# A change to a kernel

A Trainium2 kernel in raw Bass. Each change is traced through the code before it is run; then its result is given, and at the end why.

## The inputs

From the reference program:

~~~python
D_MODEL = 1024
BATCH = 1
SEQ = 256
DEPTH = 2
HEAD_DIM = 64
MIX_WIDTH = D_MODEL
MOBA_HEADS = 6
MLSTM_HEADS = 4
SWA_Q_HEADS = 6
SWA_KV_HEADS = 2
MOBA_WIDTH = MOBA_HEADS * HEAD_DIM
MLSTM_WIDTH = MLSTM_HEADS * HEAD_DIM
SWA_Q_WIDTH = SWA_Q_HEADS * HEAD_DIM
SWA_KV_WIDTH = SWA_KV_HEADS * HEAD_DIM
MOBA_BLOCK = 256
MOBA_TOPK = 3
MOBA_Q_CHUNK = 64
MLSTM_CHUNK = 64
CONV_WIDTH = 4
SWA_WINDOW = 128
ROPE_THETA = 10000.0
D_FF = 4 * D_MODEL
NORM_EPS = 1e-6
IN_SPLITS = (MOBA_WIDTH, MOBA_WIDTH, MOBA_WIDTH, SWA_Q_WIDTH, SWA_KV_WIDTH, SWA_KV_WIDTH, 2 * MLSTM_WIDTH, MLSTM_WIDTH, MLSTM_WIDTH, MLSTM_HEADS, MLSTM_HEADS)
IN_WIDTH = sum(IN_SPLITS)
GRID_W = 64
NA_HEADS = 8
NA_HEAD_DIM = 64
NA_WIN_ROWS = 8
NA_WIN_COLS = 16
NA_QCOL_BLOCK = NA_WIN_COLS
NA_KCOL_BLOCK = 2 * NA_WIN_COLS
SW_HEADS = 8
SW_KV_HEADS = 2
SW_HEAD_DIM = 64
SW_WINDOW = 128
SW_BLOCK = 128
REL_BUCKETS = 32
REL_MAX_DIST = 128
D_FF_2 = 2816
N_BRANCHES = 2
EPS = 1e-6
NEG = -1e30
def setup_inputs(seed=0):
    out = dict(first_inputs(seed))
    for name, value in second_inputs(seed + 1).items():
        if name != "x":
            out[name + "_2"] = value
    return out
def setup_inputs(seed=0):
    import zlib
    import numpy as np
    out = dict(_drawn_inputs(seed))
    spreads = {}
    factors = {'conv_b': 4.1,
     'igate_b': 8.0,
     'mlstm_norm': 4.509,
     'moba_q_norm': 8.0,
     'moba_k_norm': 8.0,
     'swa_q_norm': 8.0,
     'swa_k_norm': 8.0,
     'swa_sinks': 3.648,
     'ffn1_norm_2': 4.041,
     'mix_norm_2': 4.414,
     'b_gate_2': 8.0,
     'na_q_norm_2': 8.0,
     'na_k_norm_2': 8.0,
     'na_rpb_2': 8.0,
     'sw_q_norm_2': 8.0,
     'sw_k_norm_2': 8.0,
     'sw_sink_2': 8.0,
     't5_rel_table_2': 8.0,
     'ffn2_norm_2': 4.126}
    for name, (base, spread) in spreads.items():
        noise = np.random.default_rng([zlib.crc32(name.encode()), seed]).standard_normal(out[name].shape)
        drawn = base * np.exp(spread * noise) if base else spread * noise
        out[name] = __import__('jax').numpy.asarray(drawn.astype(out[name].dtype))
    for name, factor in factors.items():
        out[name] = (out[name] * factor).astype(out[name].dtype)
    return out
~~~

## The kernel

This version passes the check below. Parts that the changes do not touch are left out, as marked.

~~~python
from contextlib import ExitStack
import numpy as np
import concourse.bass as bass
from concourse import mybir
from concourse.alu_op_type import AluOpType as ALU
F32 = mybir.dt.float32
F32R = mybir.dt.float32r
ACT = mybir.ActivationFunctionType
X = mybir.AxisListType.X
P = 128
S = 256
T = S // P
D = 1024
DC = D // P
# ... lines 15 to 19 left out
FF1 = 4 * D
MOBA, LSTM, SWA, SWA_KV = 6, 4, 6, 2
# ... lines 22 to 33 left out
NA, SW, SW_KV = 8, 8, 2
NA_ROWS, NA_COLS = 8, 16
RPB_H, RPB_W = 2 * NA_ROWS - 1, 2 * NA_COLS - 1
WINDOW2 = 128
BUCKETS, MAX_DIST = 32, 128
FF2 = 2816
NAW, SWQW, SWKVW = NA * HD, SW * HD, SW_KV * HD
# ... lines 41 to 44 left out
ZVS = ZKS + SWKVW
ZG = ZVS + SWKVW
REL = 2 * S
# ... lines 48 to 51 left out
RAW, RING = 3, 4
PROBS = 4
TAIL = 3
AHEAD = 3
GROUP = 512
C_LN1, C_LN2, C_CONV, C_CONVB, C_IB, C_FB, C1 = 0, 8, 16, 32, 36, 37, 38
# ... lines 58 to 71 left out
OUT_ORDER = [0, 1, 2, 5, 6, 7, 3, 4]
def plan1():
    plan = []
# ... lines 75 to 81 left out
    plan = []
# ... lines 83 to 96 left out
PLAN1, PLAN2 = plan1(), plan2()
SLABS1, SLABS2 = len(PLAN1) // 2, len(PLAN2) // 2
USES1 = [len(range(s, SLABS1, RAW)) for s in range(RAW)]
USES2 = [len(range(s, SLABS2, RAW)) for s in range(RAW)]
class Book:
    def __init__(self):
        self.unit = 0
        self.made = 0
        self.fills = {}
        self.release = {}
        self.turns = 0
        self.marks = {}
    def fill(self, bank, released_by=None):
        n = self.fills[bank] = self.fills.get(bank, 0) + 1
        before = self.release.get(bank)
# ... lines 112 to 114 left out
        self.marks[name] = self.marks.get(name, 0) + n
        return self.marks[name]
def build(nc, a, out):
    ctx = ExitStack()
    with ctx:
# ... lines 120 to 126 left out
        def sem(name):
            return ctx.enter_context(nc.semaphore(name))
        x = sb("x_res", [P, T, D])
        work = sb("work", [P, 2048])
        a_hi = sb("a_hi", [P, DC, S], F32R)
        a_lo = sb("a_lo", [P, DC, S], F32R)
# ... lines 133 to 136 left out
        h_hi = sb("h_hi", [P, FF1 // P, S], F32R)
        h_lo = sb("h_lo", [P, FF1 // P, S], F32R)
# ... lines 139 to 142 left out
        ident = sb("ident", [P, P])
# ... lines 144 to 150 left out
        pcol = sb("pcol", [P, C1])
# ... lines 152 to 184 left out
        z2 = over("z2", [P, T, IN2])
# ... lines 186 to 215 left out
        acc = [ctx.enter_context(nc.psum_tensor(f"acc{i}", [P, GROUP], F32)) for i in range(4)]
        sc = [ctx.enter_context(nc.psum_tensor(f"sc{i}", [P, GROUP], F32)) for i in range(2)]
        tp = [ctx.enter_context(nc.psum_tensor(f"tp{i}", [P, GROUP], F32)) for i in range(2)]
        const_in = sem("const_in")
        x_in = sem("x_in")
        t5_dram = nc.dram_tensor("t5_by_distance", [SW, REL], F32).ap()
# ... lines 222 to 249 left out
        tp_full = [s["tp_full0"], s["tp_full1"]]
# ... lines 251 to 253 left out
        def wait(eng, what):
            if what is not None:
                eng.wait_ge(what[0], what[1])
# ... lines 257 to 259 left out
        def act_split(act, b, l, plan, slabs1, uses, to):
            while b.made < min(to, len(plan)):
                u = b.made
                name, chunks, c0, w = plan[u]
                n = len(chunks) * w
                j, slot = u // 2, (u // 2) % RAW
                if u % 2 == 0:
                    base = slabs1[slot]
                    act.wait_ge(slab_in[slot], (l * uses[slot] + base + j // RAW + 1) * 16)
                if u >= RING:
                    act.wait_ge(s["units_used"], u - RING + 1)
                nc.scalar.activation(w_hi[u % RING][:, 0:n], raw[slot][:, (u % 2) * HALF:(u % 2) * HALF + n],
                                     ACT.Copy).then_inc(s["unit_hi"], 1)
                b.made += 1
        def dve_split(dve, b, plan, to):
            while b.made < min(to, len(plan)):
                u = b.made
                name, chunks, c0, w = plan[u]
                n = len(chunks) * w
                slot = (u // 2) % RAW
                dve.wait_ge(s["unit_hi"], u + 1)
                nc.vector.tensor_tensor(w_lo[u % RING][:, 0:n], raw[slot][:, (u % 2) * HALF:(u % 2) * HALF + n],
                                        w_hi[u % RING][:, 0:n].bitcast(F32), ALU.subtract).then_inc(s["unit_lo"], 1)
                b.made += 1
                if u % 2:
                    dve.wait_ge(s["unit_lo"], u + 1)
                    dve.sem_inc(slab_free, 1)
        def products(b, plan, u, hi, lo, banks, first, last, shift, only=None):
            name, chunks, c0, w = plan[u]
            cols = min(w, GROUP)
            for i, c in enumerate(chunks):
                for t in range(T):
                    for n in range(w // cols):
# ... lines 293 to 300 left out
                        nc.tensor.matmul(o_, xh, wl, start=False, stop=False)
                        mm = nc.tensor.matmul(o_, xl, wh, start=False, stop=last and i == len(chunks) - 1)
# ... lines 303 to 309 stand in the diff
            to = [acc[i] for i in banks]
            tail = min(TAIL if len(banks) == 4 else 1, n_units)
            for n in range(n_units):
                if need is not None:
                    wait(pe, need(n))
                pe.wait_ge(s["unit_lo"], b.unit + n + 1)
                if n < n_units - tail:
                    products(b, plan, b.unit + n, hi, lo, to, n == 0, False, shift).then_inc(s["units_used"], 1)
            if tail == 1:
# ... lines 319 to 324 stand in the diff
                            mm.then_inc(s["units_used"], 1)
            b.unit += n_units
            for i in banks[:-1]:
                b.mark(f"acc_full{i}")
        def stream_done(b, banks, n_units):
            b.unit += n_units
            return [(acc_full[i], b.mark(f"acc_full{i}")) for i in banks[:-1]] + [(s["units_used"], b.unit)]
        def turn_fills(b):
            for f in range(DC // 2):
                b.turns += 1
                q = b.mark("tp") - 1
                bank = q % 2
# ... lines 337 to 371 stand in the diff
                ins = nc.scalar.activation(work[:, t * D:(t + 1) * D], x[:, t, :], ACT.Square,
# ... lines 373 to 375 left out
        def dve_norm(dve, b):
            n = b.mark("norm")
            dve.wait_ge(s["ssx_ready"], n)
            nc.vector.tensor_scalar(ms2[:, :], ss2[:, :], 1.0 / D, EPS, ALU.mult, ALU.add).then_inc(s["msx_ready"], 1)
# ... lines 380 to 382 left out
        def pool_norm(pool, b):
            n = b.mark("norm")
# ... lines 385 to 399 stand in the diff
        def layer_end(eng, name, b):
# ... lines 401 to 410 left out
        def _(sp):
# ... lines 412 to 440 left out
            with sp.Fori(0, DEPTH) as l:
                with sp.Fori(0, whole) as i:
                    for k in range(RAW):
                        src = a["slabs2"][bass.ds(l * SLABS2 + i * RAW + k, 1)].rearrange("o p n -> (o p) n")
                        sp.wait_ge(slab_free, l * SLABS2 + i * RAW + (done + k + 1 - RAW))
                        sp.dma_start(raw[k][:, :], src).then_inc(slab_in[k], 16)
                for k in range(SLABS2 - RAW * whole):
                    src = a["slabs2"][bass.ds(l * SLABS2 + (RAW * whole + k), 1)].rearrange("o p n -> (o p) n")
                    sp.wait_ge(slab_free, l * SLABS2 + (done + RAW * whole + k + 1 - RAW))
                    sp.dma_start(raw[k][:, :], src).then_inc(slab_in[k], 16)
                sp.wait_ge(slab_free, l * SLABS2 + (done + SLABS2))
                sp.sem_inc(streamed, 1)
# ... lines 453 to 467 stand in the diff
                for f in range(2):
                    bank, n, before = conv_fill(b)
                    wait(pe, before)
# ... lines 471 to 475 left out
                    mm.then_inc(tp_full[bank], 1)
# ... lines 477 to 506 left out
            def chunk_ready(n):
                if n == lstm_first:
                    pe.wait_ge(s["y_ready"], 1)
                    wait(pe, before)
                    for i in range(2):
                        for t in range(T):
                            mm = nc.tensor.transpose(tp[bank][:, i * S + t * P:i * S + (t + 1) * P],
# ... lines 514 to 529 stand in the diff
            pe_stream(pe, b, PLAN1, FF1 // P, h_hi, h_lo, range(4), released_x(b),
                      lambda n: (s["hid_lo"], n // 2 + 1) if n % 2 == 0 else None)
            b.mark("x_new", 4)
            pe.wait_ge(s["units_used"], b.unit)
# ... lines 534 to 579 left out
        HEADS1 = []
# ... lines 581 to 588 left out
        HEADS2 = []
# ... lines 590 to 653 left out
            def turn(i):
                bank, k, before = fills[i]["tp"]
                pe.wait_ge(s["prob_ready"], i + 1)
                wait(pe, before)
                blocks = 4 if full else 3
                src = prob[i % PROBS]
                for j in range(blocks):
                    frm = (j % 2) * 2 + j // 2 if full else j
                    mm = nc.tensor.transpose(tp[bank][:, j * P:(j + 1) * P], src[:, frm * P:(frm + 1) * P],
                                             ident[:, :])
                mm.then_inc(tp_full[bank], 1)
# ... lines 665 to 771 left out
        def act_heads(act, b, heads, split):
            fills = head_fills(b, heads)
            full = heads is HEADS2
            n = len(heads)
            tiles = [slice(0, S), slice(S, 2 * S)] if full else [slice(0, P), slice(P, 3 * P)]
            used = 2 * S if full else 3 * P
            probT = probT2 if full else probT1
            def exps(i):
                h, p = heads[i], i % PROBS
                if h["kind"] == "lstm":
                    act.wait_ge(s["d_seen"], h["h"] + 1)
                    for t in range(T):
                        m = gcol[:, t, 0, h["h"]:h["h"] + 1]
                        ins = nc.scalar.activation(prob[p][:, tiles[t]], prob[p][:, tiles[t]], ACT.Exp, bias=m,
                                                   scale=-1.0)
                    ins.then_inc(s["exp_done"], 1)
                    return
                soft = sum(g["kind"] != "lstm" for g in heads[:i + 1])
                act.wait_ge(s["score_seen"], soft)
                if h["sink"] is not None:
                    sk = sinks(heads)[:, h["sink"]:h["sink"] + 1]
                    nc.scalar.activation(esink[:, p, :], nmx[:, p, :], ACT.Exp, bias=sk)
                for t in range(T):
                    ins = nc.scalar.activation(prob[p][:, tiles[t]], prob[p][:, tiles[t]], ACT.Exp, scale=-1.0,
                                               bias=nmx[:, p, t:t + 1], accum_out=esum[:, p, t:t + 1])
                ins.then_inc(s["exp_done"], 1)
            def copy(i):
                bank, k, _ = fills[i]["tp"]
                act.wait_ge(tp_full[bank], k)
                nc.scalar.copy(probT[:, (i % 2) * GROUP:(i % 2) * GROUP + used], tp[bank][:, 0:used]).then_inc(s["probT_ready"], 1)
            def pair(i):
                h = heads[i]
                if h["kind"] == "lstm" or h["half"] == 0:
                    return
                bank, k, _ = fills[i]["o"]
                act.wait_ge(acc_full[bank], k)
                nc.scalar.activation(a_hi[:, h["chunk"], :], acc[bank][:, 0:S], ACT.Copy).then_inc(s["pair_hi"], 1)
            for i in range(n + 5):
                if n <= i < n + RING:
                    split(b.unit + i - n + 1)
                if i < n:
                    exps(i)
                if 3 <= i < n + 3:
                    copy(i - 3)
                if i >= 5:
                    pair(i - 5)
# ... lines 818 to 834 left out
        def act_layer1(act, l):
            b = Book()
# ... lines 837 to 846 stand in the diff
                if g == CONV_AFTER + 1:
                    for f in range(2):
                        bank, k, _ = conv_fill(b)
                        act.wait_ge(tp_full[bank], k)
# ... lines 851 to 857 stand in the diff
                for t in range(T):
                    wait(act, full[t])
                    nc.scalar.activation(z1[:, t, c0:c0 + w], acc[2 * (g % 2) + t][:, 0:w], ACT.Identity,
                                         scale=rstd[:, t:t + 1]).then_inc(s["z_act"], 1)
# ... lines 862 to 870 left out
            for f in range(5):
                bank, k, _ = heads_fill(b)
                act.wait_ge(tp_full[bank], k)
                copy_heads(hT1, kz1, f, 3, tp[bank], 2).then_inc(s["heads_t"], 1)
# ... lines 875 to 879 left out
            ins.then_inc(s["silu_conv"], 1)
# ... lines 881 to 902 stand in the diff
                if g >= 2:
                    act.wait_ge(s["act_ready"], g - 1)
                for t in range(T):
                    wait(act, full[t])
                    ins = nc.scalar.activation(act_out[g % 2][:, t, :], acc[2 * (g % 2) + t][:, 0:w], ACT.Relu,
                                               scale=rstd[:, t:t + 1])
                ins.then_inc(s["relu_out"], 1)
# ... lines 910 to 929 stand in the diff
                    gain = prow[:, 0:4 * HD].rearrange("p (y d) -> p y d", d=HD)
                    for t in range(T):
                        nc.vector.tensor_tensor(rope_gc[:, t], rope_c[:, t], gain, ALU.mult)
# ... lines 933 to 939 left out
                if g == QK_GROUP + 1:
                    dve.wait_ge(s["z_act"], 2 * (QK_GROUP + 1))
                    dve.wait_ge(s["tables_ready"], 1)
                    for h0, nh, y in TYPES1:
                        for t in range(T):
                            ins = nc.vector.tensor_tensor(by_head(qk[:, :, :])[:, t, h0:h0 + nh, :],
# ... lines 946 to 952 stand in the diff
                    tick(dve, b, dve_chain, nc.vector.tensor_reduce(ssq[:, 0:m].rearrange("p (t h) -> p t h", t=T),
                                                                    by_head(sq1[:, :, :]), X, ALU.add))
# ... lines 955 to 959 left out
            dve.wait_ge(tp_full[bank], k)
# ... lines 961 to 996 left out
            nc.vector.scalar_tensor_tensor(out=g_row[:, 1, :], in0=g_cum[:, :], scalar=-1.0, in1=g_m[:, :],
                                           op0=ALU.mult, op1=ALU.subtract).then_inc(s["gate_rows"], 1)
            for f in range(5):
                heads_fill(b)
            bank, k, _ = gcol_fill(b)
# ... lines 1002 to 1008 stand in the diff
                                                                   in1=den[:, :, :], op0=ALU.mult, op1=ALU.max))
            tick(dve, b, dve_chain, nc.vector.tensor_tensor(dabs[:, :, :], dabs[:, :, :], floor[:, :, :], ALU.max))
            tick(dve, b, dve_chain, nc.vector.reciprocal(drec[:, :, :], dabs[:, :, :]))
            dve.wait_ge(s["units_used"], b.unit)
            dve.wait_ge(acc_full[2], b.marks["acc_full2"])
            m = T * LSTM
            nc.vector.tensor_tensor(lstm_h[:, :, :].rearrange("p t (h d) -> p (t h) d", d=HD),
                                    acc[2][:, :].rearrange("p (m d) -> p m d", d=HD),
                                    drec[:, :, :].rearrange("p t h -> p (t h)").unsqueeze(2).broadcast_to([P, m, HD]),
                                    ALU.mult).then_inc(s["lstm_seen"], 1)
# ... lines 1019 to 1022 left out
            tick(dve, b, dve_chain, nc.vector.tensor_tensor(lstm_q[:, :, :], lstm_h[:, :, :], lstm_h[:, :, :], ALU.mult))
            tick(dve, b, dve_chain, nc.vector.tensor_reduce(ssq[:, 0:m].rearrange("p (t h) -> p t h", t=T),
# ... lines 1025 to 1051 stand in the diff
                nc.vector.tensor_tensor(r, r, r, ALU.mult).then_inc(s["act_ready"], 1)
                b.mark("act_ready")
# ... lines 1054 to 1061 stand in the diff
            b = Book()
            pool_norm(pool, b)
# ... lines 1064 to 1083 left out
        def pool_end(pool):
            pool.wait_ge(layer_done, 3)
            pool.sem_clear(range(min(nums), max(nums) + 1))
# ... lines 1087 to 1112 stand in the diff
                act_split(act, b, l, PLAN2, base, USES2, b.unit + n + AHEAD)
                full = stream_done(b, (0, 1), n)
# ... lines 1115 to 1119 left out
                for t in range(T):
                    wait(act, full[t])
                    ins = nc.scalar.activation(silu_out[:, t, 0:w], acc[t][:, 0:w], ACT.Silu, scale=rstd[:, t:t + 1])
                ins.then_inc(s["silu_done"], 1)
                if g:
                    act_hidden(act, b, g - 1, FG2[g - 1][1])
# ... lines 1126 to 1139 stand in the diff
                dve_split(dve, b, PLAN2, b.unit + n + AHEAD)
                stream_done(b, (0, 1), n)
                if g:
                    dve_hidden(dve, b, g - 1, FG2[g - 1][1])
                dve_split(dve, b, PLAN2, b.unit + n + AHEAD)
                full = stream_done(b, (2, 3), n)
                dve.wait_ge(s["silu_done"], b.mark("silu"))
                if g == 0:
                    dve.wait_ge(s["rstd_ready"], rn)
                for t in range(T):
                    wait(dve, full[t])
                    ins = nc.vector.scalar_tensor_tensor(out=act_out[g % 2][:, t, 0:w], in0=acc[2 + t][:, 0:w],
                                                         scalar=rstd[:, t:t + 1], in1=silu_out[:, t, 0:w],
# ... lines 1153 to 1160 stand in the diff
        def z2_released(g):
            if g < PLAIN2:
# ... lines 1163 to 1180 stand in the diff
                for f in range(7):
                    bank, n, before = heads_fill(b)
                    wait(pe, before)
                    for i, c in enumerate(TILES2[2 * f:2 * f + 2]):
                        for t in range(T):
                            mm = nc.tensor.transpose(tp[bank][:, i * S + t * P:i * S + (t + 1) * P],
# ... lines 1187 to 1202 stand in the diff
            b = Book()
# ... lines 1204 to 1216 stand in the diff
                n = len(by_columns("", D, c0, w))
                if g == HEADS_AFTER + 1:
                    for f in range(7):
                        bank, k, _ = heads_fill(b)
                        m = len(TILES2[2 * f:2 * f + 2])
                        act.wait_ge(tp_full[bank], k)
                        copy_heads(hT2, kz2, f, 4, tp[bank], m).then_inc(s["heads_t"], 1)
# ... lines 1224 to 1227 left out
                if g < PLAIN2:
                    wait(act, full[0])
                    nc.scalar.activation(z2[:, 0, c0:c0 + w], acc[2 * (g % 2)][:, 0:w], ACT.Identity,
                                         scale=rstd[:, 0:1]).then_inc(s["z_act"], 1)
                if g == PLAIN2 - 1:
                    act.wait_ge(s["z_act"], PLAIN2)
                    act.wait_ge(s["z_dve"], PLAIN2)
                    for h0, c1, m in RUNS2:
                        ins = nc.scalar.activation(sq2[:, :, h0 * HD:(h0 + m) * HD], z2[:, :, c1:c1 + m * HD],
# ... lines 1237 to 1251 stand in the diff
            layer_end(act, "act", b)
        def dve_layer2(dve, l):
            b = Book()
# ... lines 1255 to 1263 stand in the diff
            for g, (c0, w) in enumerate(IN2_GROUPS):
                n = len(by_columns("", D, c0, w))
                dve_split(dve, b, PLAN2, b.unit + n + AHEAD)
                full = stream_done(b, (2 * (g % 2), 2 * (g % 2) + 1), n)
# ... lines 1268 to 1293 left out
                if g == PLAIN2 + 1:
                    dve.wait_ge(s["rsh_ready"], 1)
                    for h0, c1, m in RUNS2:
                        zz = by_head(z2[:, :, c1:c1 + m * HD])
# ... lines 1298 to 1303 stand in the diff
                            ins = nc.vector.tensor_tensor(zz, zz, gain2[:, y:y + 1, :].broadcast_to([P, m, HD]),
                                                          ALU.mult)
                    ins.then_inc(s["normed"], 1)
            for f in range(7):
# ... lines 1308 to 1318 stand in the diff
                        c = ZG + (i // 2) * D + n * GROUP
                        to = work[:, t * D + n * GROUP:t * D + (n + 1) * GROUP] if i == 0 else act_out[0][:, t, :]
                        ins = nc.vector.tensor_tensor(to, acc[i + t][:, :], z2[:, t, c:c + GROUP], ALU.mult)
                    ins.then_inc(s[done], 1)
                dve.wait_ge(s["sw_out"], n + 1)
# ... lines 1324 to 1333 stand in the diff
            b = Book()
# ... lines 1335 to 1395 left out
    scale = np.array([-HD ** -0.5, 1, -HD ** -0.5, 1], f)
# ... lines 1397 to 1464 left out
~~~

## The check

Each version is built for the chip and then run in the instruction-level simulator with its race detector on. The run must end, and the outputs must be finite and agree with the reference within bounds. A version can fail by a data race, a semaphore race, a deadlock, NaN or inf, wrong values, a read of memory that it has not written, or a refusal by the build. The simulator fills memory that was never written with NaN and refuses most reads of bytes that still belong to an earlier tile. The race detector takes semaphore waits and drains, with what follows from them, as order. Queue order serves between TensorE's matmuls and transposes, except in the row-tile case below; on another engine it does not order a compute instruction's write after an earlier compute instruction's read, whatever the distance. It also counts as data races, when nothing orders them, two engines on one PSUM bank and 32-partition quadrant, reads included; two matmuls from different row tiles of one tiling mode into one bank and quadrant; and two Pool instructions in which different Q7 cores both read or both write the same 16 partitions, the cores being counted from each operand's start partition. A wait on an engine's compute instruction covers its earlier compute instructions. Most reads of SBUF or PSUM bytes last written under another tensor's name are refused, padding included.

## Change 1, to the kernel above

~~~diff
--- before.py
+++ after.py
@@ -303,7 +303,7 @@
                         if last and i == len(chunks) - 1 and bank != len(banks) - 1:
                             mm.then_inc(acc_full[acc.index(banks[bank])], 1)
             return mm
-        def pe_stream(pe, b, plan, n_units, hi, lo, banks, released_by, need=None, shift=0):
+        def pe_stream(pe, b, plan, n_units, hi, lo, banks, released_by, need=None, shift=0, late=None):
             for k, i in enumerate(banks):
                 _, before = b.fill(("acc", i), released_by[k])
                 wait(pe, before)
@@ -319,6 +319,8 @@
                 products(b, plan, b.unit + n, hi, lo, to, n == 0, True, shift).then_inc(s["units_used"], 1)
             else:
                 for bank in range(len(banks)):
+                    if bank == len(banks) - 1 and late is not None:
+                        late()
                     for n in range(n_units - tail, n_units):
                         mm = products(b, plan, b.unit + n, hi, lo, to, n == 0, n == n_units - 1, shift, bank)
                         if bank == len(banks) - 1:
@@ -337,35 +339,72 @@
                 n, before = b.fill(("tp", bank), (s["turn_lo"], b.turns))
                 yield f, bank, n, before, b.turns
         def pe_turn(pe, b, src, need):
-            for f, bank, n, before, k in turn_fills(b):
-                wait(pe, need(f))
-                wait(pe, before)
-                for i in range(2):
-                    for t in range(T):
+            fills = list(turn_fills(b))
+            def do(n):
+                for f, bank, _, before, k in fills[:n]:
+                    wait(pe, need(f))
+                    wait(pe, before)
+                    for i in range(2):
+                        for t in range(T):
+                            c = 2 * f + i
+                            mm = nc.tensor.transpose(tp[bank][:, i * S + t * P:i * S + (t + 1) * P],
+                                                     src(t, c), ident[:, :])
+                    mm.then_inc(tp_full[bank], 1)
+                del fills[:n]
+            return do
+        def turned(b, turn, per=2, last=None):
+            last = b.turns if last is None else last
+            def need(n):
+                if n in (3 - per, 4 - per):
+                    turn(1)
+                return (s["turn_lo"], last - 3 + n * per // 2)
+            return need
+        def act_turn(act, b, gain):
+            fills = list(turn_fills(b))
+            def do(n):
+                for f, bank, k, _, _ in fills[:n]:
+                    act.wait_ge(tp_full[bank], k)
+                    for i in range(2):
                         c = 2 * f + i
-                        mm = nc.tensor.transpose(tp[bank][:, i * S + t * P:i * S + (t + 1) * P],
-                                                 src(t, c), ident[:, :])
-                mm.then_inc(tp_full[bank], 1)
-        def turned(b):
-            return lambda n: (s["turn_lo"], b.turns - 3 + n)
-        def act_turn(act, b, gain):
-            for f, bank, n, before, k in turn_fills(b):
-                act.wait_ge(tp_full[bank], n)
-                for i in range(2):
-                    c = 2 * f + i
-                    g = 1.0 if gain is None else pcol[:, gain + c:gain + c + 1]
-                    ins = nc.scalar.activation(a_hi[:, c, :], tp[bank][:, i * S:(i + 1) * S], ACT.Identity, scale=g)
-                ins.then_inc(s["turn_hi"], 1)
+                        g = 1.0 if gain is None else pcol[:, gain + c:gain + c + 1]
+                        ins = nc.scalar.activation(a_hi[:, c, :], tp[bank][:, i * S:(i + 1) * S], ACT.Identity,
+                                                   scale=g)
+                    ins.then_inc(s["turn_hi"], 1)
+                del fills[:n]
+            return do
         def dve_turn(dve, b, gain):
-            for f, bank, n, before, k in turn_fills(b):
-                dve.wait_ge(s["turn_hi"], k)
-                for i in range(2):
-                    c = 2 * f + i
-                    g = 1.0 if gain is None else pcol[:, gain + c:gain + c + 1]
-                    ins = nc.vector.scalar_tensor_tensor(out=a_lo[:, c, :], in0=tp[bank][:, i * S:(i + 1) * S],
-                                                         scalar=g, in1=a_hi[:, c, :].bitcast(F32),
-                                                         op0=ALU.mult, op1=ALU.subtract)
-                ins.then_inc(s["turn_lo"], 1)
+            fills = list(turn_fills(b))
+            def do(n):
+                for f, bank, _, _, k in fills[:n]:
+                    dve.wait_ge(s["turn_hi"], k)
+                    for i in range(2):
+                        c = 2 * f + i
+                        g = 1.0 if gain is None else pcol[:, gain + c:gain + c + 1]
+                        ins = nc.vector.scalar_tensor_tensor(out=a_lo[:, c, :], in0=tp[bank][:, i * S:(i + 1) * S],
+                                                             scalar=g, in1=a_hi[:, c, :].bitcast(F32),
+                                                             op0=ALU.mult, op1=ALU.subtract)
+                    ins.then_inc(s["turn_lo"], 1)
+                del fills[:n]
+            return do
+        def act_next(b, split, turn):
+            split(b.unit + 1)
+            turn(2)
+            split(b.unit + 2)
+            turn(1)
+            split(b.unit + 3)
+            turn(1)
+        def dve_next(b, split, add, turn):
+            split(b.unit + 1)
+            if add is not None:
+                add(3)
+            turn(1)
+            if add is not None:
+                add(1)
+            turn(1)
+            split(b.unit + 2)
+            turn(1)
+            split(b.unit + 3)
+            turn(1)
         def act_norm(act, b, need):
             wait(act, need)
             for t in range(T):
@@ -385,15 +424,17 @@
             pool.wait_ge(s["msx_ready"], n)
             nc.gpsimd.tensor_tensor(rstd[:, :], ms2[:, :], half[:, 0:T], ALU.pow).then_inc(s["rstd_ready"], 1)
         def dve_add_x(dve, b, scale, n_units):
-            full = stream_done(b, range(4), n_units)
-            for n in range(2):
-                for t in range(T):
-                    i = n * T + t
-                    wait(dve, full[i])
+            banks = list(enumerate(stream_done(b, range(4), n_units)))
+            def do(k):
+                for i, full in banks[:k]:
+                    wait(dve, full)
+                    n, t = i // T, i % T
                     xs = x[:, t, n * GROUP:(n + 1) * GROUP]
                     nc.vector.scalar_tensor_tensor(out=xs, in0=acc[i][:, :], scalar=scale, in1=xs, op0=ALU.mult,
                                                    op1=ALU.add).then_inc(s["x_new"], 1)
                     b.mark("x_new")
+                del banks[:k]
+            return do
         def released_x(b):
             m = b.marks.get("x_new", 0)
             return [(s["x_new"], m + 1 + i) for i in range(4)]
@@ -453,15 +494,21 @@
             sp.wait_ge(x_final, 1)
             sp.dma_start(out.rearrange("o (t p) d -> p (o t) d", p=P), x[:, :, :]).then_inc(stored, 16)
             sp.wait_ge(stored, 16)
+        def x_need(b, to_come=0):
+            k = b.marks.get("x_new", 0) + to_come
+            return lambda f: (s["x_new"], k - 2 + 2 * (f // 2))
+        def x_chunk(t, c):
+            return x[:, t, c * P:(c + 1) * P]
         QK_GROUP = (QK1 * HD - 1) // GROUP
         CONV_AFTER = (ZXF + LSTM - 1) // GROUP + 1
         def pe_layer1(pe):
             b = Book()
-            pe_turn(pe, b, lambda t, c: x[:, t, c * P:(c + 1) * P], lambda f: None)
+            turn = pe_turn(pe, b, x_chunk, lambda f: None)
+            turn(2)
             for g, (c0, w) in enumerate(groups(IN1)):
                 pe_stream(pe, b, PLAN1, len(by_columns("", D, c0, w)), a_hi, a_lo,
                           [2 * (g % 2), 2 * (g % 2) + 1], [(s["z_act"], 2 * g + 1), (s["z_act"], 2 * g + 2)],
-                          turned(b) if g == 0 else None)
+                          turned(b, turn) if g == 0 else None)
                 if g != CONV_AFTER:
                     continue
                 pe.wait_ge(s["z_act"], 2 * CONV_AFTER)
@@ -514,16 +561,16 @@
                                                      lstm_h[:, t, i * P:(i + 1) * P], ident[:, :])
                     mm.then_inc(tp_full[bank], 1)
                 return (s["pair_lo"], min(n, lstm_first) + 1)
-            pe_stream(pe, b, PLAN1, DC, a_hi, a_lo, range(4), released_x(b), chunk_ready)
+            b_x = released_x(b)
+            turn = pe_turn(pe, b, x_chunk, x_need(b, 4))
+            pe_stream(pe, b, PLAN1, DC, a_hi, a_lo, range(4), b_x, chunk_ready, late=lambda: turn(1))
+            turn(1)
             b.mark("x_new", 4)
-            xn = b.marks["x_new"]
-            pe_turn(pe, b, lambda t, c: x[:, t, c * P:(c + 1) * P],
-                    lambda f: (s["x_new"], xn - 2 + 2 * (f // 2)))
             gs = groups(FF1)
             for g, (c0, w) in enumerate(gs):
                 pe_stream(pe, b, PLAN1, len(by_columns("", D, c0, w)), a_hi, a_lo,
                           [2 * (g % 2), 2 * (g % 2) + 1], [(s["relu_out"], g + 1)] * 2,
-                          turned(b) if g == 0 else None)
+                          turned(b, turn) if g == 0 else None)
                 if g:
                     pe_hidden(pe, b, g - 1, gs[g - 1][1])
             pe_hidden(pe, b, len(gs) - 1, gs[-1][1])
@@ -837,10 +884,10 @@
             act.dma_start(prow[:, 0:R1], a["prow1"][bass.ds(l, 1)].rearrange("o p n -> (o p) n")
                           .broadcast_to([P, R1])).then_inc(s["rows_in"], 16)
             zero = [0] * RAW
-            act_split(act, b, l, PLAN1, zero, USES1, 2)
+            def split(to):
+                act_split(act, b, l, PLAN1, zero, USES1, to)
             act.wait_ge(s["cols_ready"], 1)
-            act_turn(act, b, C_LN1)
-            act_split(act, b, l, PLAN1, zero, USES1, AHEAD)
+            act_next(b, split, act_turn(act, b, C_LN1))
             act_norm(act, b, None)
             for g, (c0, w) in enumerate(groups(IN1)):
                 n = len(by_columns("", D, c0, w))
@@ -851,7 +898,7 @@
                         nc.scalar.copy(xT[:, 2 * f:2 * f + 2, :], tp[bank][:, :].rearrange("p (c s) -> p c s", s=S))\
                             .then_inc(s["conv_seen"], 1)
                     gate_fill(b)
-                act_split(act, b, l, PLAN1, zero, USES1, b.unit + n + AHEAD)
+                split(b.unit + n + AHEAD)
                 full = stream_done(b, (2 * (g % 2), 2 * (g % 2) + 1), n)
                 if g == 0:
                     act.wait_ge(s["rstd_ready"], 1)
@@ -881,22 +928,21 @@
             gcol_fill(b)
             act.wait_ge(s["gcol_ready"], 1)
             nc.scalar.activation(floor[:, :, :], gcol[:, :, 1, :], ACT.Exp).then_inc(s["floor_ready"], 1)
-            act_heads(act, b, HEADS1, lambda to: act_split(act, b, l, PLAN1, zero, USES1, to))
-            act_split(act, b, l, PLAN1, zero, USES1, b.unit + OUT_ORDER.index(3) + AHEAD)
+            act_heads(act, b, HEADS1, split)
+            split(b.unit + OUT_ORDER.index(3) + AHEAD)
             bank, n, _, k = y_fill(b)
             act.wait_ge(tp_full[bank], n)
             nc.scalar.activation(a_hi[:, 3:5, :], tp[bank][:, :].rearrange("p (c s) -> p c s", s=S), ACT.Copy)\
                 .then_inc(s["pair_hi"], 1)
-            act_split(act, b, l, PLAN1, zero, USES1, b.unit + DC + AHEAD)
+            split(b.unit + DC)
             stream_done(b, range(4), DC)
             b.mark("x_new", 4)
-            act_turn(act, b, C_LN2)
+            act_next(b, split, act_turn(act, b, C_LN2))
             act_norm(act, b, (s["x_new"], b.marks["x_new"]))
-            act_split(act, b, l, PLAN1, zero, USES1, b.unit + RING)
             gs = groups(FF1)
             for g, (c0, w) in enumerate(gs):
                 n = len(by_columns("", D, c0, w))
-                act_split(act, b, l, PLAN1, zero, USES1, b.unit + n + AHEAD)
+                split(b.unit + n + AHEAD)
                 full = stream_done(b, (2 * (g % 2), 2 * (g % 2) + 1), n)
                 if g == 0:
                     act.wait_ge(s["rstd_ready"], 2)
@@ -910,20 +956,20 @@
                 if g:
                     act_hidden(act, b, g - 1, gs[g - 1][1])
             act_hidden(act, b, len(gs) - 1, gs[-1][1])
-            act_split(act, b, l, PLAN1, zero, USES1, len(PLAN1))
+            split(len(PLAN1))
             layer_end(act, "act", b)
         def dve_layer1(dve, l):
             b = Book()
             nc.vector.tensor_copy(pcol[:, 0:C1], pcol1[:, bass.ds(l, 1), :].rearrange("p o n -> p (o n)"))\
                 .then_inc(s["cols_ready"], 1)
             dve.wait_ge(s["cols_ready"], 1)
-            dve_split(dve, b, PLAN1, 2)
-            dve_turn(dve, b, C_LN1)
-            dve_split(dve, b, PLAN1, AHEAD)
+            def split(to):
+                dve_split(dve, b, PLAN1, to)
+            dve_next(b, split, None, dve_turn(dve, b, C_LN1))
             dve_norm(dve, b)
             for g, (c0, w) in enumerate(groups(IN1)):
                 n = len(by_columns("", D, c0, w))
-                dve_split(dve, b, PLAN1, b.unit + min(2, n) + AHEAD)
+                split(b.unit + min(2, n) + AHEAD)
                 if g == 1:
                     dve.wait_ge(const_in, 16 * n_const)
                     dve.wait_ge(s["rows_in"], 16)
@@ -946,7 +992,7 @@
                                                           by_head(z1[:, :, 0:QK1 * HD])[:, t, h0:h0 + nh, :],
                                                           rope_gc[:, t, y:y + 1, :].broadcast_to([P, nh, HD]), ALU.mult)
                     ins.then_inc(s["rope_a_ready"], 1)
-                dve_split(dve, b, PLAN1, b.unit + n + AHEAD)
+                split(b.unit + n + AHEAD)
                 if g == QK_GROUP + 1:
                     m = T * QK1
                     dve.wait_ge(s["sq_ready"], 1)
@@ -1002,7 +1048,7 @@
             dve.wait_ge(tp_full[bank], k)
             nc.vector.tensor_copy(gcol[:, :, :, :].rearrange("p t i h -> p (t i h)"), tp[bank][:, 0:4 * LSTM])\
                 .then_inc(s["gcol_ready"], 1)
-            dve_heads(dve, b, HEADS1, lambda to: dve_split(dve, b, PLAN1, to))
+            dve_heads(dve, b, HEADS1, split)
             dve.wait_ge(s["prob_ready"], len(HEADS1))
             dve.wait_ge(s["floor_ready"], 1)
             tick(dve, b, dve_chain, nc.vector.scalar_tensor_tensor(out=dabs[:, :, :], in0=den[:, :, :], scalar=-1.0,
@@ -1025,27 +1071,25 @@
                                                             by_head(lstm_q[:, :, :]), X, ALU.add))
             nc.vector.tensor_scalar(msq[:, 0:m], ssq[:, 0:m], 1.0 / HD, EPS, ALU.mult, ALU.add)\
                 .then_inc(s["ms_ready"], 1)
-            dve_split(dve, b, PLAN1, b.unit + RING + 2)
+            split(b.unit + RING + 2)
             dve.wait_ge(s["rsh_ready"], 2)
             hh = lstm_h[:, :, :].rearrange("p t (h d) -> p (t h) d", d=HD)
             tick(dve, b, dve_chain, nc.vector.tensor_tensor(hh, hh, rstd_h[:, 0:m].unsqueeze(2)
                                                             .broadcast_to([P, m, HD]), ALU.mult))
             g = prow[:, R_MN:R_MN + LSTM * HD].unsqueeze(1).broadcast_to([P, T, LSTM * HD])
             nc.vector.tensor_tensor(lstm_h[:, :, :], lstm_h[:, :, :], g, ALU.mult).then_inc(s["y_ready"], 1)
-            dve_split(dve, b, PLAN1, b.unit + OUT_ORDER.index(3) + AHEAD)
+            split(b.unit + OUT_ORDER.index(3) + AHEAD)
             bank, n, _, k = y_fill(b)
             dve.wait_ge(s["pair_hi"], k)
             nc.vector.tensor_tensor(a_lo[:, 3:5, :], tp[bank][:, :].rearrange("p (c s) -> p c s", s=S),
                                     a_hi[:, 3:5, :].bitcast(F32), ALU.subtract).then_inc(s["pair_lo"], 1)
-            dve_split(dve, b, PLAN1, b.unit + DC + AHEAD)
-            dve_add_x(dve, b, 1.0, DC)
-            dve_turn(dve, b, C_LN2)
+            split(b.unit + DC)
+            dve_next(b, split, dve_add_x(dve, b, 1.0, DC), dve_turn(dve, b, C_LN2))
             dve_norm(dve, b)
-            dve_split(dve, b, PLAN1, b.unit + RING)
             gs = groups(FF1)
             for g, (c0, w) in enumerate(gs):
                 n = len(by_columns("", D, c0, w))
-                dve_split(dve, b, PLAN1, b.unit + n + AHEAD)
+                split(b.unit + n + AHEAD)
                 stream_done(b, (2 * (g % 2), 2 * (g % 2) + 1), n)
                 dve.wait_ge(s["relu_out"], g + 1)
                 r = act_out[g % 2][:, :, :]
@@ -1054,8 +1098,8 @@
                 if g:
                     dve_hidden(dve, b, g - 1, gs[g - 1][1])
             dve_hidden(dve, b, len(gs) - 1, gs[-1][1])
-            dve_split(dve, b, PLAN1, len(PLAN1))
-            dve_add_x(dve, b, 1.0, FF1 // P)
+            split(len(PLAN1))
+            dve_add_x(dve, b, 1.0, FF1 // P)(4)
             dve.wait_ge(s["x_new"], b.marks["x_new"])
             layer_end(dve, "dve", b)
         def pool_layer1(pool):
@@ -1087,26 +1131,31 @@
             for e in go.values():
                 pool.sem_inc(e, 1)
         FG2 = groups(FF2)
-        def pe_ffn2(pe, b, need):
-            pe_turn(pe, b, lambda t, c: x[:, t, c * P:(c + 1) * P], need)
+        def pe_ffn2(pe, b, turn, turn_next):
             hid0 = b.marks.get("hid", 0)
             for g, (c0, w) in enumerate(FG2):
                 n = len(by_columns("", D, c0, w))
                 k = b.mark("silu")
                 pe_stream(pe, b, PLAN2, n, a_hi, a_lo, [0, 1], [(s["silu_done"], k)] * 2,
-                          turned(b) if g == 0 else None)
+                          turned(b, turn) if g == 0 else None)
                 if g:
                     pe_hidden(pe, b, g - 1, FG2[g - 1][1])
                 pe_stream(pe, b, PLAN2, n, a_hi, a_lo, [2, 3], [(s["act_ready"], k)] * 2)
             pe_hidden(pe, b, len(FG2) - 1, FG2[-1][1])
-            pe_stream(pe, b, PLAN2, FF2 // P, h_hi, h_lo, range(4), released_x(b),
-                      lambda n: (s["hid_lo"], hid0 + n // 2 + 1) if n % 2 == 0 else None)
+            b_x = released_x(b)
+            if turn_next:
+                turn = pe_turn(pe, b, x_chunk, x_need(b, 4))
+            pe_stream(pe, b, PLAN2, FF2 // P, h_hi, h_lo, range(4), b_x,
+                      lambda n: (s["hid_lo"], hid0 + n // 2 + 1) if n % 2 == 0 else None,
+                      late=(lambda: turn(2)) if turn_next else None)
             b.mark("x_new", 4)
+            return turn
         def act_ffn2(act, b, l, base, need):
             gain = b.mark("ffn") - 1
-            act_turn(act, b, 2 * DC * gain)
+            def split(to):
+                act_split(act, b, l, PLAN2, base, USES2, to)
+            act_next(b, split, act_turn(act, b, 2 * DC * gain))
             act_norm(act, b, need)
-            act_split(act, b, l, PLAN2, base, USES2, b.unit + RING)
             rn = b.marks["norm"]
             for g, (c0, w) in enumerate(FG2):
                 n = len(by_columns("", D, c0, w))
@@ -1126,14 +1175,15 @@
                 act_split(act, b, l, PLAN2, base, USES2, b.unit + n + AHEAD)
                 stream_done(b, (2, 3), n)
             act_hidden(act, b, len(FG2) - 1, FG2[-1][1])
-            act_split(act, b, l, PLAN2, base, USES2, b.unit + FF2 // P + AHEAD)
+            act_split(act, b, l, PLAN2, base, USES2, b.unit + FF2 // P)
             stream_done(b, range(4), FF2 // P)
             b.mark("x_new", 4)
-        def dve_ffn2(dve, b):
+        def dve_ffn2(dve, b, add):
             gain = b.mark("ffn") - 1
-            dve_turn(dve, b, 2 * DC * gain)
+            def split(to):
+                dve_split(dve, b, PLAN2, to)
+            dve_next(b, split, add, dve_turn(dve, b, 2 * DC * gain))
             dve_norm(dve, b)
-            dve_split(dve, b, PLAN2, b.unit + RING)
             rn = b.marks["norm"]
             for g, (c0, w) in enumerate(FG2):
                 n = len(by_columns("", D, c0, w))
@@ -1153,8 +1203,8 @@
                                                          op0=ALU.mult, op1=ALU.mult)
                 ins.then_inc(s["act_ready"], 1)
             dve_hidden(dve, b, len(FG2) - 1, FG2[-1][1])
-            dve_split(dve, b, PLAN2, b.unit + FF2 // P + AHEAD)
-            dve_add_x(dve, b, 0.5, FF2 // P)
+            dve_split(dve, b, PLAN2, b.unit + FF2 // P)
+            return dve_add_x(dve, b, 0.5, FF2 // P)
         NG2 = len(IN2_GROUPS)
         PLAIN2 = len(groups(ZG))
         Z_DVE2 = PLAIN2 + 2 * (NG2 - PLAIN2)
@@ -1163,18 +1213,16 @@
                 return [(s["z_act"], g + 1), (s["z_dve"], g + 1)]
             k = PLAIN2 + 2 * (g - PLAIN2)
             return [(s["z_dve"], k + 1), (s["z_dve"], k + 2)]
-        def x_need(b):
-            k = b.marks["x_new"]
-            return lambda f: (s["x_new"], k - 2 + 2 * (f // 2))
         TILES2 = [c + i * P for c in (ZQA, ZQS, ZKA) for i in range(4)] + [ZKS]
         HEADS_AFTER = PLAIN2 + 2
         def pe_layer2(pe):
             b = Book()
-            pe_ffn2(pe, b, lambda f: None)
-            pe_turn(pe, b, lambda t, c: x[:, t, c * P:(c + 1) * P], x_need(b))
+            turn = pe_turn(pe, b, x_chunk, lambda f: None)
+            turn(2)
+            turn = pe_ffn2(pe, b, turn, True)
             for g, (c0, w) in enumerate(IN2_GROUPS):
                 pe_stream(pe, b, PLAN2, len(by_columns("", D, c0, w)), a_hi, a_lo, [2 * (g % 2), 2 * (g % 2) + 1],
-                          z2_released(g), turned(b) if g == 0 else None)
+                          z2_released(g), turned(b, turn) if g == 0 else None)
                 if g != HEADS_AFTER:
                     continue
                 pe.wait_ge(s["normed"], 1)
@@ -1187,16 +1235,20 @@
                                                      z2[:, t, c:c + P], ident[:, :])
                     mm.then_inc(tp_full[bank], 1)
             pe_heads(pe, b, HEADS2)
+            turn = pe_turn(pe, b, lambda t, c: work[:, t * D + c * P:t * D + (c + 1) * P],
+                           lambda f: (s["merged"], f // 2 + 1))
             for n in range(2):
                 pe_stream(pe, b, PLAN2, 2, a_hi, a_lo, [0, 1], [(s["na_out"], n + 1)] * 2,
                           lambda i: (s["pair_lo"], 8) if n == 0 and i == 0 else None)
+                if n == 1:
+                    turn(2)
                 pe_stream(pe, b, PLAN2, 2, a_hi, a_lo, [2, 3], [(s["sw_out"], n + 1)] * 2, None, NAW // P)
-            pe_turn(pe, b, lambda t, c: work[:, t * D + c * P:t * D + (c + 1) * P],
-                    lambda f: (s["merged"], f // 2 + 1))
-            pe_stream(pe, b, PLAN2, DC, a_hi, a_lo, range(4), released_x(b),
-                      lambda n: (s["turn_lo"], b.turns - 3 + n // 2))
+            b_x = released_x(b)
+            next_turn = pe_turn(pe, b, x_chunk, x_need(b, 4))
+            pe_stream(pe, b, PLAN2, DC, a_hi, a_lo, range(4), b_x, turned(b, turn, 1, b.turns - 4),
+                      late=lambda: next_turn(2))
             b.mark("x_new", 4)
-            pe_ffn2(pe, b, x_need(b))
+            pe_ffn2(pe, b, next_turn, False)
             pe.wait_ge(s["units_used"], b.unit)
             layer_end(pe, "pe", b)
         def act_layer2(act, l):
@@ -1204,13 +1256,14 @@
             base = [DEPTH * u for u in USES1]
             act.dma_start(prow[:, 0:R2], a["prow2"][bass.ds(l, 1)].rearrange("o p n -> (o p) n")
                           .broadcast_to([P, R2])).then_inc(s["rows_in"], 16)
-            act_split(act, b, l, PLAN2, base, USES2, 2)
+            def split(to):
+                act_split(act, b, l, PLAN2, base, USES2, to)
             act.wait_ge(s["cols_ready"], 1)
             act_ffn2(act, b, l, base, None)
+            act_next(b, split, act_turn(act, b, DC))
             act.wait_ge(s["x_new"], b.marks["x_new"])
             act.dma_start(na_bias[:, :, :, :], na_skew[bass.ds(l, 1)].rearrange("o p t h k -> (o p) t h k"))\
                 .then_inc(s["bias_in"], 16)
-            act_turn(act, b, DC)
             act_norm(act, b, (s["x_new"], b.marks["x_new"]))
             rn = b.marks["norm"]
             for g, (c0, w) in enumerate(IN2_GROUPS):
@@ -1237,15 +1290,16 @@
                                                    ACT.Square)
                     ins.then_inc(s["sq_ready"], 1)
             act.wait_ge(s["z_dve"], Z_DVE2)
-            zg = z2[:, :, ZG:ZG + 2 * D]
-            nc.scalar.activation(zg, zg, ACT.Sigmoid).then_inc(s["g_ready"], 1)
-            act_heads(act, b, HEADS2, lambda to: act_split(act, b, l, PLAN2, base, USES2, to))
-            act_split(act, b, l, PLAN2, base, USES2, b.unit + 8 + AHEAD)
+            act_heads(act, b, HEADS2, split)
+            zg = z2[:, :, ZG:ZG + 2 * D].rearrange("p t (i n c) -> p t i n c", i=2, n=2)
+            for n in range(2):
+                nc.scalar.activation(zg[:, :, :, n, :], zg[:, :, :, n, :], ACT.Sigmoid).then_inc(s["g_ready"], 1)
+            split(b.unit + 8 + 1)
             for n in range(2):
                 stream_done(b, (0, 1), 2)
                 stream_done(b, (2, 3), 2)
-            act_turn(act, b, None)
-            act_split(act, b, l, PLAN2, base, USES2, b.unit + DC + AHEAD)
+            act_next(b, split, act_turn(act, b, None))
+            split(b.unit + DC)
             stream_done(b, range(4), DC)
             b.mark("x_new", 4)
             act_ffn2(act, b, l, base, (s["x_new"], b.marks["x_new"]))
@@ -1255,9 +1309,10 @@
             nc.vector.tensor_copy(pcol[:, 0:C2], pcol2[:, bass.ds(l, 1), :].rearrange("p o n -> p (o n)"))\
                 .then_inc(s["cols_ready"], 1)
             dve.wait_ge(s["cols_ready"], 1)
-            dve_split(dve, b, PLAN2, 2)
-            dve_ffn2(dve, b)
-            dve_turn(dve, b, DC)
+            def split(to):
+                dve_split(dve, b, PLAN2, to)
+            add = dve_ffn2(dve, b, None)
+            dve_next(b, split, add, dve_turn(dve, b, DC))
             dve_norm(dve, b)
             rn = b.marks["norm"]
             nh = 2 * NA + SW + SW_KV
@@ -1298,6 +1353,7 @@
                         r = rstd_h[:, 0:T * nh].rearrange("p (t h) -> p t h", t=T)[:, :, h0:h0 + m]
                         ins = nc.vector.tensor_tensor(zz, zz, r.unsqueeze(3).broadcast_to([P, T, m, HD]), ALU.mult)
                     tick(dve, b, dve_chain, ins)
+                if g == PLAIN2 + 2:
                     for y, (c1, m) in enumerate(TYPES2):
                         for t in range(T):
                             zz = by_head(z2[:, :, c1:c1 + m * HD])[:, t]
@@ -1308,11 +1364,15 @@
                 heads_fill(b)
             dve.wait_ge(t5_in, 16)
             dve.wait_ge(s["bias_ready"], 1)
-            dve_heads(dve, b, HEADS2, lambda to: dve_split(dve, b, PLAN2, to))
-            dve.wait_ge(s["g_ready"], 1)
+            dve_heads(dve, b, HEADS2, split)
+            turn = dve_turn(dve, b, None)
             for n in range(2):
                 for i, done in ((0, "na_out"), (2, "sw_out")):
-                    dve_split(dve, b, PLAN2, b.unit + 2 + AHEAD)
+                    split(b.unit + 2 + (AHEAD if n == 0 else 1))
+                    if i == 0:
+                        dve.wait_ge(s["g_ready"], n + 1)
+                    elif n == 1:
+                        turn(2)
                     full = stream_done(b, (i, i + 1), 2)
                     for t in range(T):
                         wait(dve, full[t])
@@ -1324,10 +1384,12 @@
                 both = work[:, :].rearrange("p (t d) -> p t d", t=T)[:, :, n * GROUP:(n + 1) * GROUP]
                 nc.vector.tensor_tensor(both, both, act_out[0][:, :, :], ALU.add).then_inc(s["merged"], 1)
                 dve.wait_ge(s["merged"], n + 1)
-            dve_turn(dve, b, None)
-            dve_split(dve, b, PLAN2, b.unit + DC + AHEAD)
-            dve_add_x(dve, b, 1.0, DC)
-            dve_ffn2(dve, b)
+            split(b.unit + 2)
+            turn(1)
+            split(b.unit + 3)
+            turn(1)
+            split(b.unit + DC)
+            dve_ffn2(dve, b, dve_add_x(dve, b, 1.0, DC))(4)
             dve.wait_ge(s["x_new"], b.marks["x_new"])
             layer_end(dve, "dve", b)
         def pool_layer2(pool):
~~~

### Trace

1. Hunks in order.
   - `pe_stream` gets `late`, called before the last bank's tail.
   - `pe_turn`, `act_turn`, `dve_turn` become closures over listed fills (tp banks, `tp_full`, `turn_hi`, `turn_lo`, `a_hi`, `a_lo`). `turned` issues turns inside `need`. `act_next` and `dve_next` interleave weight splits, x additions and turns.
   - `dve_add_x` becomes a closure (`acc`, `x`, `x_new`). `x_need` moves up and gains `to_come`; `x_chunk` is new.
   - Layer 1: PE, ACT and DVE use these; the splits past the out projection shrink from `DC + AHEAD` to `DC`.
   - FFN2: the same, with the next turn started inside its last stream.
   - Layer 2: the merged turn starts before the last `sw` stream; the `na_bias` DMA moves after `act_next`; the sigmoid moves after the heads in two halves (`g_ready` to 2); the gain multiply moves to `g == PLAIN2 + 2`.

2. Do listed fills change the numbers? `turn_fills` still executes `b.turns += 1`, `b.mark("tp")` and `b.fill` per yield, only earlier in the Book. It matters if another tp fill comes between creation and use. On PE in layer 1, `chunk_ready` uses an already bound `bank` and `before` (the binding line is left out), and no fill call stands in its printed body. ACT and DVE both call `y_fill` before creating their turns. In layer 2, past the one at the layer's start, creation follows `pe_heads` or the last `pe_hidden`. Bank sequences agree on what is printed.

3. Layer 1 start, b.unit=0, turns=4. PE issues f0, f1. `need(0)` gives turn_lo>=1; `need(1)` issues f2 and gives 2; `need(2)` issues f3 and gives 3; `need(3)` gives 4. ACT: unit 0, f0, f1, unit 1, f2, unit 2, f3. DVE: unit 0, f0, f1, unit 1, f2, unit 2, f3. PE f2 waits for its tp bank, released by turn_lo 1, and DVE f0 needs only ACT f0. Unit 1's lo comes before DVE f2; unit 2's lo needs f2, which PE issued at n=1. Unit 3's lo comes after both norms: `act_norm` needs no PE work, and `dve_norm` waits on `ssx_ready`. No cycle.

4. Out projection of layer 1, 8 units ending at U. With TAIL=3 the main part leaves units_used=U-3. `need` and `unit_lo` are awaited for all eight first, so the y transposes at index 6 precede `late`. ACT's unit U needs `u - RING + 1` = U-3, met before the last bank. DVE then does `add(3)`: banks 0, 1, 2 carry `acc_full` increments before `late`. PE's `late` f0 wants x_new>=k-2, which is the first two additions. Then bank 3's tail runs, units_used reaches U, `add(1)` passes. ACT's unit U+1 wants U-2, given by bank 3's first tail unit. This ordering closes.

5. Does ACT overwrite `a_hi` while bank 3's tail still reads it? The tail units use OUT_ORDER[5:8] = 7, 3, 4. `late=lambda: turn(1)` issues f0 only, chunks 0 and 1. f1 has chunks 2 and 3, and its transpose is issued after `pe_stream`. ACT waits `tp_full`, a PE increment later than all earlier PE reads; the Trainium skill's TensorE page says that matmuls complete in program order. `a_lo` is written only after `turn_hi`, hence also later. No overlap.

6. x itself: f0 and f1 read columns 0..511, banks 0 and 1 (t=0, 1). `add(3)` and `add(1)` write columns 512..1023 meanwhile. f2 and f3 wait x_new>=k. PSUM: DVE reads acc 0..2 while PE writes acc 3; transposes write tp banks only. The acc releases `b_x` are taken before `b.mark("x_new", 4)`, giving m+1..m+4, the order in which `do` adds.

7. FFN2's last stream: 22 units reading `h_hi`/`h_lo`, so `late` turning f0 and f1 writes free `a` chunks, after the earlier PE readers. ACT reaches `act_next` straight after `b.unit + FF2 // P`; DVE gets `add` back from `dve_ffn2` and passes it to `dve_next`. For the second call `dve_add_x(dve, b, 1.0, DC)` is evaluated as an argument, so b.unit is already advanced, matching ACT's `stream_done`. The returned 0.5 closure is called with 4 at the end.

8. Merged part, units from B.
   - ACT splits to B+9; unit B+8 needs units_used>=B+5, the first unit of the second `na` stream.
   - DVE n=0: to B+5, then B+7. n=1: `na` needs B+7; `sw` takes B+6+2+1=B+9. PE's second `na` needs unit_lo B+6, its second `sw` B+8; each stands before the DVE wait that depends on it.
   - PE `turn(2)` comes after the second `na`, needing merged>=1, already given. DVE `turn(2)` waits for ACT f0, f1, reached after ACT's B+9. No loop.
   - `a_hi` chunks 0..3 are rewritten; the remaining `sw` stream has shift `NAW // P` = 4, chunks 4..7. f0 and f1 read work columns 0..511, while n=1 products write 512..1023; the strided n=1 addition follows `turn(2)`.

9. Final `DC` stream of layer 2: `turned(b, turn, 1, b.turns - 4)` subtracts the next turn's four. n=0, 1 need f0; n=2 issues f2 and needs f1 done; n=3 issues f3; n=4 needs f2; n=7 needs f3. Unit_lo B+10 precedes DVE f2; B+11 needs f2, issued at n=2; B+12 follows f3, issued at n=3. Tail chunks, if the plan runs 0..7, are 5..7, while `late` turns f0 and f1 (0..3); the plan's order here is left out, though the `n // 2` need agrees with ascending chunks.

10. `work` is also `act_norm`'s square output. ACT writes it after x_new reaches its full mark, hence after PE's last transposes of `work` and the stream that follows them.

11. Sigmoid: the view (i n c) at fixed n gives columns ZG + i*1024 + n*512, exactly DVE's `c = ZG + (i // 2) * D + n * GROUP`. DVE waits g_ready n+1 before either half. z_dve was awaited before the heads. The operand is partition plus t, i, c, three free dims, a shape depth that DVE operands here already have. DVE's n=0 reads and ACT's n=1 writes are disjoint elements.

12. Gain multiply at `PLAIN2 + 2`: 2048 gate columns give four groups, so that trip exists. `normed` is incremented under the new `if`; PE waits for it after stream PLAIN2+2, and ACT's copies come at PLAIN2+3. DVE's work at PLAIN2+2 needs only that stream and its units. The last `tick` orders it after the rstd multiply (its body is not printed).

13. The `na_bias` DMA still follows the same `x_new` wait on ACT, only later. `rstd` is rewritten behind ACT's ssx_ready and DVE's msx_ready, both later than the old readers on those engines.

14. No fault was found. The riskiest access is ACT writing `a_hi` during a stream's last bank; it is closed by `turn(1)` against tail chunks 7, 3, 4 and by the `tp_full` wait. Residual doubt rests on left-out lines (y fill binding, plan order, DVE group lines). The forecast is a pass.

Verdict before the run: it passes the check (chance of passing: 84 in 100).

### Result

The version passed the check.

## Why change 1 passed

A near version deadlocked:

~~~text
DeadlockException: Deadlock detected!
simulate(): machine quiescent with 36 timeline(s) still parked — deadlock:
  core 0 I-4053: parked on SemWait { wait: SyncWait { sync_type: semaphore, id: 124, ant_name: Some("unit_lo"), wait_mode: sem_ge_imm, wait_value: Some(112), wait_reg: None }, receive_overhead_ns: 29 }
  core 0 I-6422: parked on SemWait { wait: SyncWait { sync_type: semaphore, id: 127, ant_name: Some("tp_full1"), wait_mode: sem_ge_imm, wait_value: Some(23), wait_reg: None }, receive_overhead_ns: 8 }
~~~

From that version to this one:

~~~diff
--- before.py
+++ after.py
@@ -356,8 +356,7 @@
             last = b.turns if last is None else last
             def need(n):
-                c = n * per
-                if c in (2, 4):
+                if n in (3 - per, 4 - per):
                     turn(1)
-                return (s["turn_lo"], last - 3 + c // 2)
+                return (s["turn_lo"], last - 3 + n * per // 2)
             return need
         def act_turn(act, b, gain):
~~~

The fragile place is the last `DC` stream of layer 2, with `turned(b, turn, 1, b.turns - 4)`. In `pe_stream`, `need(n)` comes before `pe.wait_ge(s["unit_lo"], b.unit + n + 1)`. DVE runs `split(b.unit + 3)`, `turn(1)` for f3, and only then `split(b.unit + DC)`, which gives the fourth unit's low half. So f3's transposes must be issued before PE waits for that unit, at n=3.

`if n in (3 - per, 4 - per)` with per=1 issues f2 at n=2 and f3 at n=3, ahead of that wait. The near version's `c = n * per` and `if c in (2, 4)` put f3 at n=4. PE then waits at n=3 for a low half that DVE makes after f3, while f3 waits for PE. The message fits: one timeline parked on `unit_lo` 112, likely PE with b.unit 108, and one on `tp_full1` 23, likely ACT at f3's odd bank. It does not name engines. With per=2 both forms issue at n=1 and n=2, and the returned thresholds are identical, so only this stream differed.

The deciding rule is from the code: each queue is in order, and a wait must not precede the issue of what its producer needs.

The trace in hindsight. The forecast was right. Step 9 decided it: "n=3 issues f3" and "B+12 follows f3" are the two facts whose order the near version broke, though the step did not say that `need(3)` runs before the unit_lo B+12 wait.

Step 8 is false in "needing merged>=1, already given": no printed wait makes it given when PE arrives. It is harmless, since of PE's work DVE's first merge needs only earlier streams. Step 9's "n=7 needs f3" places that need one unit late: `n * per // 2` is already 3 at n=6, so `need(6)` returns the threshold of f3. That is harmless too, since f3 is issued at n=3.

Steps 2, 9 and 12 rested partly on left-out lines: the y fill binding, the plan's chunk order and the body of `tick`. The pass settles these for the simulator only; a chip was not run.

To carry over. When transposes are issued from inside a stream's per-unit callback, list for each unit what the other engines must finish before making that unit, and check that PE issues it before its own wait; repeat this for each value of a stride parameter such as `per`.
